# A change to a kernel

A Trainium2 kernel in raw Bass. Each change is traced through the code before it is run; then its result is given, and at the end why.

## The inputs

From the reference program:

~~~python
D_MODEL = 1024
BATCH = 1
SEQ = 512
DEPTH = 1
CHUNK = 64
Q_BLOCK = 128
EPS = 1e-6
NEG_INF = -1e30
N_ATTN_HEADS = 8
HEAD_DIM = D_MODEL // (2 * N_ATTN_HEADS)
V_HEAD_DIM = 2 * HEAD_DIM
QK_WIDTH = N_ATTN_HEADS * 2 * HEAD_DIM
ATTN_WIDTH = N_ATTN_HEADS * V_HEAD_DIM
D_RNN = (5 * D_MODEL) // 4
RNN_BLOCK = 64
N_RNN_BLOCKS = D_RNN // RNN_BLOCK
CONV_WIDTH = 4
RG_C = 8.0
N_BRANCH = 2
IN_SPLITS = (QK_WIDTH, 2 * QK_WIDTH, 2 * QK_WIDTH + ATTN_WIDTH,
             2 * QK_WIDTH + ATTN_WIDTH + D_RNN, 2 * QK_WIDTH + ATTN_WIDTH + 2 * D_RNN)
IN_COLS = 2 * QK_WIDTH + ATTN_WIDTH + 2 * D_RNN + N_BRANCH * D_MODEL
PEER_HEADS = 8
PEER_N_KEYS = 128
PEER_N_EXPERTS = PEER_N_KEYS ** 2
PEER_QDIM = 256
PEER_HALF = PEER_QDIM // 2
PEER_TOPK = 16
PEER_BLOCK = 128
MEM_LEN = 256
HEAD_DIM_2 = 64
ATTN_WIDTH_2 = D_MODEL // 2
N_Q_HEADS = ATTN_WIDTH_2 // HEAD_DIM_2
N_KV_HEADS = N_Q_HEADS // 4
Q_PER_KV = N_Q_HEADS // N_KV_HEADS
WINDOW = 128
BLOCK = 128
def setup_inputs(seed=0):
    out = dict(first_inputs(seed))
    for name, value in second_inputs(seed + 1).items():
        if name != "x":
            out[name + "_2"] = value
    return out
def setup_inputs(seed=0):
    import zlib
    import numpy as np
    out = dict(_drawn_inputs(seed))
    spreads = {}
    factors = {'b_gate': 4.836,
     'q_norm_g': 3.118,
     'k_norm_g': 2.879,
     'lambda_k2': 5.692,
     'subln_g': 2.781,
     'b_rg_a': 8.0,
     'b_rg_x': 8.0,
     'g_ffn1_2': 2.948,
     'g_mix_2': 3.229,
     'g_q_2': 8.0,
     'g_k_2': 8.0,
     'sinks_2': 200.0,
     'b_dw_2': 17.972,
     'g_conv_ln_2': 17.658,
     'b_conv_ln_2': 44.163,
     'g_mem_2': 8.0,
     'g_mq_2': 8.0,
     'g_mk_2': 8.0,
     'g_ffn2_2': 3.291}
    for name, (base, spread) in spreads.items():
        noise = np.random.default_rng([zlib.crc32(name.encode()), seed]).standard_normal(out[name].shape)
        drawn = base * np.exp(spread * noise) if base else spread * noise
        out[name] = jnp.asarray(drawn.astype(out[name].dtype))
    for name, factor in factors.items():
        out[name] = (out[name] * factor).astype(out[name].dtype)
    return out
~~~

## The kernel

This version passes the check below. Parts that the changes do not touch are left out, as marked.

~~~python
from contextlib import ExitStack
import concourse.bass as bass
from concourse import mybir
F32 = mybir.dt.float32
F32R = mybir.dt.float32r
BF16 = mybir.dt.bfloat16
U32 = mybir.dt.uint32
I32 = mybir.dt.int32
ALU = mybir.AluOpType
ACT = mybir.ActivationFunctionType
AX_X = mybir.AxisListType.X
T = 512
D = 1024
EPS = 1e-6
LAM_INIT = 0.2
INV_FREQ = [1.0, 0.1939227432012558, 0.03760603070259094, 0.007292664609849453,
            0.0014142135623842478, 0.00027424818836152554, 5.3182957344688475e-05,
            1.0313385246263351e-05]
PCOLS = {}
def _cols():
    at = 0
    for name, n in (("norm1_g", 8), ("b_gate", 16), ("q_norm_g", 1), ("k_norm_g", 1), ("subln_g", 1),
                    ("conv_w", 40), ("conv_b", 10), ("b_rg_a", 10), ("b_rg_x", 10), ("rg_lambda", 10),
                    ("norm2_g", 8), ("g_ffn1_2", 8), ("g_mix_2", 8), ("g_q_2", 1), ("g_k_2", 1),
                    ("sinks_2", 8), ("w_dw_2", 62), ("b_dw_2", 2), ("g_conv_ln_2", 2),
                    ("b_conv_ln_2", 2), ("g_mem_2", 8), ("g_mq_2", 1), ("g_mk_2", 1), ("g_ffn2_2", 8)):
        PCOLS[name] = at
        at += n
    return at
NP = _cols()
C_ID, C_ONE, C_BLK, C_IOTA, C_PERM, C_MASK2, C_MASK1, C_INVF, C_EPS, C_EPS2, C_HPI, NC_ = (
    0, 128, 256, 384, 512, 640, 896, 960, 961, 962, 963, 964)
FG = [(0, 8), (8, 8), (16, 6)]
def unit_order():
# ... lines 35 to 47 left out
    U = [("pu", i, 1024) for i in range(128)]
# ... lines 49 to 53 left out
    for g in range(16):
        for half in range(2):
            u += [("pv", (g * 2 + half) * 4 + p, 1024) for p in range(4)]
    for f in ("1", "2"):
        if f == "2":
# ... lines 59 to 68 left out
class Queue:
    def __init__(self, sem):
        self.sem, self.items, self.n, self.seen = sem, [], 0, {}
    def wait(self, toks):
        for t in toks:
            if t is None:
                continue
            sem, v = t
            if self.seen.get(id(sem), 0) < v:
                self.seen[id(sem)] = v
                self.items.append((0, sem, v))
    def put(self, f, w=(), inc=True):
        self.wait(w)
        self.items.append((1, f, inc))
        if inc:
            self.n += 1
            return (self.sem, self.n)
        return None
    def emit(self, eng):
        for kind, a, b in self.items:
            if kind == 0:
                eng.wait_ge(a, b)
            elif kind == 2:
                a(eng).then_inc(b, 16)
            elif b:
                a(eng).then_inc(self.sem, 1)
            else:
                a(eng)
class Vec(Queue):
    def tt(self, out, a, b, op, w=()):
        return self.put(lambda e: e.tensor_tensor(out, a, b, op), w)
    def ts(self, out, a, s1, s2, op0, op1=None, w=()):
        if op1 is None:
            return self.put(lambda e: e.tensor_scalar(out, a, s1, None, op0), w)
        return self.put(lambda e: e.tensor_scalar(out, a, s1, s2, op0, op1), w)
    def stt(self, out, a, s, b, op0, op1, w=()):
        return self.put(lambda e: e.scalar_tensor_tensor(out=out, in0=a, scalar=s, in1=b, op0=op0, op1=op1), w)
    def recip(self, out, a, w=()):
        return self.put(lambda e: e.reciprocal(out, a), w)
    def copy(self, out, a, w=()):
        return self.put(lambda e: e.tensor_copy(out, a), w)
    def red(self, out, a, op, w=()):
        return self.put(lambda e: e.tensor_reduce(out, a, AX_X, op), w)
    def max8(self, out, a, w=()):
        return self.put(lambda e: e.max(out, a), w)
    def idx8(self, out, m, a, w=()):
        return self.put(lambda e: e.max_index(out, m, a), w)
    def rep8(self, out, m, a, w=()):
        return self.put(lambda e: e.match_replace(out, m, a, -3.0e38), w)
    def scan(self, out, a, b, w=()):
        return self.put(lambda e: e.tensor_tensor_scan(out, a, b, 0.0, ALU.mult, ALU.add), w)
    def fill(self, out, v, w=()):
        return self.put(lambda e: e.memset(out, v), w)
# ... lines 122 to 137 left out
    def copy(self, out, a, w=()):
        return self.put(lambda e: e.activation(out, a, ACT.Copy), w)
class Ten(Queue):
    def mm(self, out, l, r, start, stop, w=(), inc=False):
        return self.put(lambda e: e.matmul(out, l, r, start=start, stop=stop, skip_group_check=True), w, inc)
    def mm3(self, out, lh, ll, rh, rl, start, stop, w=(), inc=False):
        self.mm(out, lh, rh, start, False, w)
        self.mm(out, lh, rl, False, False)
        return self.mm(out, ll, rh, False, stop, (), inc)
    def tr(self, out, a, ident, w=(), inc=False):
        return self.put(lambda e: e.transpose(out, a, ident), w, inc)
class Sync(Queue):
    def dma(self, out, a, sem, w=()):
        self.wait(w)
        self.items.append((2, lambda e: e.dma_start(out, a), sem[0]))
        sem[1] += 16
        return (sem[0], sem[1])
class Slot:
    def __init__(self, ap, sem=None):
        self.ap, self.free, self.held, self.sem = ap, (), False, sem
    def give(self, *toks):
        assert self.held
        self.held, self.free = False, toks
class Slots:
    def __init__(self, slots):
        self.slots, self.i = slots, 0
    def take(self):
        for _ in range(len(self.slots)):
            s = self.slots[self.i % len(self.slots)]
            self.i += 1
            if not s.held:
                s.held = True
                return s
        raise AssertionError("no free slot")
def f(ap):
    return ap.bitcast(F32)
def build(nc, a, out, stop_after=None, dbg=None):
    with ExitStack() as ctx:
        nsem = [0]
        def sem():
            nsem[0] += 1
            return ctx.enter_context(nc.semaphore(f"s{nsem[0]}"))
        base = 16512
        pos = [base]
        def at(name, cols, dt, offset=None, size=4):
            off = pos[0] if offset is None else offset
            t = nc.alloc_sbuf_tensor_at(name, [128, cols], dt, offset=off)
            if offset is None:
                pos[0] += (cols * size + 31) // 32 * 32
            return t, off
        NRAW, NW = 5, 5
# ... lines 189 to 206 left out
        pb = [ctx.enter_context(nc.psum_tensor(f"pb{i}", [128, 512], F32)) for i in range(8)]
        gd = nc.dram_tensor("gd", [128, 128, 512], F32).ap()
        ad = nc.dram_tensor("ad", [128, 128, 512], F32).ap()
        V, A, P, G, S = Vec(sem()), Act(sem()), Ten(sem()), Vec(sem()), Sync(sem())
        def cst(c, n):
            return cst_t[:, c:c + n]
        def prm(name, i=0, n=1):
            return prm_t[:, PCOLS[name] + i:PCOLS[name] + i + n]
        ident, ones, blk, iota = cst(C_ID, 128), cst(C_ONE, 128), cst(C_BLK, 128), cst(C_IOTA, 128)
        perm, invf, eps, eps2, hpi = cst(C_PERM, 128), cst(C_INVF, 1), cst(C_EPS, 1), cst(C_EPS2, 1), cst(C_HPI, 1)
        X = [X_t[:, 512 * k:512 * k + 512] for k in range(8)]
# ... lines 218 to 220 left out
        bank = [Slot(pb[i][:, :]) for i in range(8)]
# ... lines 222 to 227 left out
        def w_load():
            j = st["dma"]
            if j >= len(units):
                return
            name, i, n = units[j]
            r = j % NRAW
            landed[j] = S.dma(raw_t[:, r * 1024:r * 1024 + n], a[name][i, :, 0:n], wsem[r], w=raw_free[r])
            st["dma"] += 1
        def w_split():
            j = st["split"]
            if j >= len(units):
                return
            n = units[j][2]
# ... lines 241 to 252 left out
        def w_get(name, i, ahead=NW - 1):
            j = st["get"]
            assert units[j][:2] == (name, i), (units[j], name, i)
            while st["split"] < min(j + ahead, len(units)):
                w_split()
            st["get"] += 1
            hi, lo, t = parted.pop(j)
            return hi, lo, t, j
        def w_done(j, tok):
            part_free[j % NW] = (tok,)
        c_sem, p_sem, x_sem = [sem(), 0], [sem(), 0], [[sem(), 0] for _ in range(4)]
        def load_x(w=()):
            return [S.dma(X_t[:, 1024 * i:1024 * i + 1024].rearrange("p (k t) -> p k t", k=2),
                          a["x"][:, 2 * i:2 * i + 2, :], x_sem[i], w=w) for i in range(4)]
# ... lines 267 to 278 left out
        def sums(chunks, toks, lhs, b, n):
            last = None
            for k, c in enumerate(chunks):
                s = scr.take()
                t = A.act(s.ap[:, 0:n], c, ACT.Square, w=(toks[k],) + tuple(s.free))
                last = P.mm(b.ap[:, 0:n], lhs, s.ap[:, 0:n], k == 0, k == len(chunks) - 1,
                            w=(t,) + (tuple(b.free) if k == 0 else ()), inc=True)
                s.give(last)
            return last
        def rstd(b, n, width, tok, gain=1.0, bias=None):
            r = scr.take()
            t = A.act(r.ap[:, 0:n], b.ap[:, 0:n], ACT.Ln, w=(tok,) + tuple(r.free),
                      scale=gain / width, bias=eps if bias is None else bias)
            b.give(t)
            t = A.act(r.ap[:, 0:n], r.ap[:, 0:n], ACT.Exp, w=(t,), scale=-0.5)
            return r, t
        def norm(chunks, toks, gains, hi, lo, n, free=(), beside=None):
# ... lines 296 to 302 left out
            res, prev = [], None
            for k in range(len(chunks) + 1):
                if k < len(chunks):
                    s = scr.take()
                    t1 = V.stt(s.ap[:, 0:n], chunks[k], gains[k], r.ap[:, 0:n], ALU.mult, ALU.mult,
                               w=(t,) + tuple(s.free))
                    t2 = A.copy(hi[k], s.ap[:, 0:n], w=(t1,) + tuple(free))
                if prev is not None:
# ... lines 311 to 313 left out
                    res.append(t3)
                prev = (s, k, t2) if k < len(chunks) else None
            r.give(res[-1])
            return res
        def linear(name, i, b, hh, hl, toks, n=T, w=(), start=True, stop=True, kk=8, take=True):
            hi, lo, t, j = w_get(name, i)
            if take:
                assert not b.held
                b.held = True
                w = tuple(w) + tuple(b.free)
            for k in range(kk):
                last = P.mm3(b.ap[:, 0:n], hi[:, 128 * k:128 * k + 128], lo[:, 128 * k:128 * k + 128],
                             hh[k], hl[k], start and k == 0, stop and k == kk - 1,
                             w=((t,) + tuple(w) if k == 0 else ()) + (toks[k],), inc=k == kk - 1)
            w_done(j, last)
            return last
        def linear2(names, bs, hh, hl, toks):
            us = [w_get(n, i, NW - 1 - e) for e, (n, i) in enumerate(names)]
            last = [None, None]
            for k in range(8):
                for e in range(2):
                    hi, lo, t, j = us[e]
                    last[e] = P.mm3(bs[e].ap, hi[:, 128 * k:128 * k + 128], lo[:, 128 * k:128 * k + 128],
                                    hh[k], hl[k], k == 0, k == 7,
                                    w=((t,) + tuple(bs[e].free) if k == 0 else ()) + (toks[k],), inc=k == 7)
            for e in range(2):
                w_done(us[e][3], last[e])
            return last
        def linear_g(name, i, b, hh, hl, toks, n=T, cuts=(4,)):
            hi, lo, t, j = w_get(name, i)
            for k in range(8):
                if k in cuts:
                    yield
                last = P.mm3(b.ap[:, 0:n], hi[:, 128 * k:128 * k + 128], lo[:, 128 * k:128 * k + 128],
                             hh[k], hl[k], k == 0, k == 7,
                             w=((t,) + tuple(b.free) if k == 0 else ()) + (toks[k],), inc=k == 7)
            w_done(j, last)
            return last
        def yield_all(g):
            while True:
                try:
                    next(g)
                except StopIteration as e:
                    return e.value
        def parts(src, hi, lo, w=(), free=()):
            t = A.copy(hi, src, w=tuple(w) + tuple(free))
            return V.tt(lo, src, f(hi), ALU.subtract, w=(t,) + tuple(w))
# ... lines 361 to 508 left out
        def region(o, n):
            return S_t[:, o:o + n]
        def regionf(o, n):
            return ST_t[:, o:o + n]
# ... lines 513 to 533 left out
        def group_sums(sq, tok, lhs, n=T):
            b = pbank.take()
            t = P.mm(b.ap[:, 0:n], lhs, sq[:, 0:n], True, True, w=(tok,) + tuple(b.free), inc=True)
            return b, t
        def root(b, t, width, gain=1.0, bias=None, n=T):
            return rstd(b, n, width, t, gain, bias)
        def scaled(r, t, gain, xf, n=T):
            t = V.stt(xf[:, 0:n], xf[:, 0:n], gain, r.ap[:, 0:n], ALU.mult, ALU.mult, w=(t,))
            r.give(t)
            return t
        def parts_in_place(hi, lo, lof, t, w=()):
            t = A.copy(hi, lof, w=(t,) + tuple(w))
            return V.tt(lo, lof, f(hi), ALU.subtract, w=(t,))
        def raw_and_squares(b, t, xf, sqf, free, n=T):
            t1 = A.copy(xf[:, 0:n], b.ap[:, 0:n], w=(t,) + tuple(free))
            t2 = A.act(sqf[:, 0:n], b.ap[:, 0:n], ACT.Square)
            b.give(t2)
            return t2
        def rows_of(xf, t, hi, lo, n=4):
            b = pbank.take()
            for k in range(n):
                tt = P.tr(b.ap[:, 128 * k:128 * k + 128], xf[:, 128 * k:128 * k + 128], ident,
                          w=(t,) + (tuple(b.free) if k == 0 else ()), inc=k == n - 1)
            t = parts(b.ap[:, 0:128 * n], hi, lo, w=(tt,))
            b.give(t)
            return t
        ready = {}
        past = {"scores": -1, "values": -1}
        o_wait = []
        o_tok = [None] * 8
        def o_norms(b_and_r):
            for h, r, t in b_and_r:
                t = scaled(r, t, prm("subln_g"), olf[h])
                o_tok[h] = parts_in_place(oh[h], ol[h], olf[h], t)
        def o_roots():
            res = []
            while o_wait:
                h, t = o_wait.pop(0)
                b, t = group_sums(ohf[h], t, ones)
                r, t = root(b, t, 128, gain=1.0 / 0.64, bias=eps2)
                res.append((h, r, t))
            return res
        def proj():
            for h in range(8):
                i = h % 2
                q_h, q_l, k_h, k_l = qk[i]
                qf, kf = (qkf[i][1], qkf[i][0]), (qkf[i][3], qkf[i][2])
                b = pbank.take()
                t = yield from linear_g("w_in", h, b, Hh, Hl, h1)
                while past["scores"] < h - 2:
                    yield
                tq = raw_and_squares(b, t, qf[0], qf[1], qk_free[i])
                yield
                b = pbank.take()
                t = yield from linear_g("w_in", 8 + h, b, Hh, Hl, h1)
                tk = raw_and_squares(b, t, kf[0], kf[1], qk_free[i])
                yield
                bv = pbank.take()
                lv = linear_g("w_in", 16 + h, bv, Hh, Hl, h1, cuts=(2, 5))
                next(lv)
                rs = []
                for x, sq in ((tq, qf[1]), (tk, kf[1])):
                    b, t = group_sums(sq, x, blk)
                    rs.append(root(b, t, 64))
                ors = o_roots()
                next(lv)
                t1 = scaled(*rs[0], prm("q_norm_g"), qf[0])
                t2 = scaled(*rs[1], prm("k_norm_g"), kf[0])
                t1 = parts_in_place(q_h, q_l, qf[0], t1)
                t2 = parts_in_place(k_h, k_l, kf[0], t2)
                ready[h] = [t1, t2, None]
                yield
                t = yield from lv
                while past["values"] < h - 2:
                    yield
                t = A.copy(vvf[i][1], bv.ap, w=(t,) + vv_free[i])
                bv.give(t)
                o_norms(ors)
                yield
                ready[h][2] = rows_of(vvf[i][1], t, vv[i][0], vv[i][1])
        class Item:
            pass
        def first_scores(it):
            h, qb = it.h, it.qb
            while h not in ready:
                next(side)
            tq, tk = ready[h][0:2]
            q_h, q_l, k_h, k_l = qk[h % 2]
            n = it.n = 128 * (qb + 1)
            sb = sbank.take()
            for c in range(2):
                b, r = sb.ap[c].ap, slice(64 * c, 64 * c + 64)
                P.mm3(b[:, 0:n], q_h[r, 128 * qb:128 * qb + 128], q_l[r, 128 * qb:128 * qb + 128],
                      k_h[r, 0:n], k_l[r, 0:n], True, False, w=(tq, tk) + tuple(sb.free))
                t = P.mm(b[:, n - 64:n], idb_t[:, :], m1b_t[:, :], False, True, w=(masks,), inc=True)
            if qb == 3:
                qk_free[h % 2] = (t,)
                past["scores"] = h
            soft(it, sb, t, n, None)
        def soft(it, sb, tok, n, sink):
            s = it.small = small.take()
            mx, nm, sm = (s.ap[:, 4 * i:4 * i + 2] for i in range(3))
            t1 = V.red(mx[:, 0:1], sb.ap[0].ap[:, 0:n], ALU.max, w=(tok,) + tuple(s.free))
            t = V.red(mx[:, 1:2], sb.ap[1].ap[:, 0:n], ALU.max)
            if sink is None:
                t = V.ts(nm, mx, -0.125, None, ALU.mult, w=(t,))
            else:
                t = V.stt(mx, mx, 0.125, sink, ALU.mult, ALU.max, w=(t,))
                t = V.ts(nm, mx, -1.0, None, ALU.mult, w=(t,))
            it.p = []
            for c in range(2):
                p = scr.take()
                te = A.act(p.ap[:, 0:n], sb.ap[c].ap[:, 0:n], ACT.Exp, w=(t,) + tuple(p.free),
                           scale=0.125, bias=nm[:, c:c + 1], acc=sm[:, c:c + 1])
                it.p.append(p)
            sb.give(te)
            if sink is not None:
                sk_ = s.ap[:, 12:14]
                t = V.tt(sk_, sink, nm, ALU.add, w=(t,))
                te = A.act(sk_, sk_, ACT.Exp, w=(t,))
            it.t = te
        def first_weigh(it):
            rc, sm = it.small.ap[:, 16:18], it.small.ap[:, 8:10]
            n = it.n
            t = V.recip(rc, sm, w=(it.t,))
            t = V.tt(rc[:, 1:2], rc[:, 1:2], neglam, ALU.mult, w=(t,))
            p0, p1 = it.p
            t = V.ts(p1.ap[:, 0:n], p1.ap[:, 0:n], rc[:, 1:2], None, ALU.mult, w=(t,))
            t = V.stt(p0.ap[:, 0:n], p0.ap[:, 0:n], rc[:, 0:1], p1.ap[:, 0:n], ALU.mult, ALU.add, w=(t,))
            p1.give(t)
            it.small.give(t)
            it.t = t
        def first_turn(it):
            n = it.qb + 1
            for k in range(n):
                ks = slice(128 * k, 128 * k + 128)
                t = P.tr(tbank.ap[:, ks], it.p[0].ap[:, ks], ident,
                         w=(it.t,) + (tuple(tbank.free) if k == 0 else ()), inc=k == n - 1)
            it.p[0].give(t)
            d = it.d = dts.take()
            it.t = parts(tbank.ap[:, 0:128 * n], d.ap[0][:, 0:128 * n], d.ap[1][:, 0:128 * n], w=(t,),
                         free=tuple(d.free))
            tbank.free = (it.t,)
        def first_values(it):
            h, qb, i = it.h, it.qb, it.h % 2
            while ready[h][2] is None:
                next(side)
            d = it.d
            for k in range(qb + 1):
                vs = slice(128 * k, 128 * k + 128)
                t = P.mm3(obank.ap[:, 128 * qb:128 * qb + 128], vv[i][0][:, vs], vv[i][1][:, vs],
                          d.ap[0][:, vs], d.ap[1][:, vs], k == 0, k == qb,
                          w=(it.t, ready[h][2]) + (tuple(obank.free) if qb == 0 and k == 0 else ()),
                          inc=k == qb)
            d.give(t)
            if qb == 3:
                vv_free[i] = (t,)
                past["values"] = h
                t1 = A.copy(olf[h], obank.ap, w=(t, rn_last))
                t1 = A.act(ohf[h], obank.ap, ACT.Square)
                obank.free = (t1,)
                o_wait.append((h, t1))
        def pipeline(items, fns, step):
            scores, weigh, turn, values = fns
            for n in range(len(items) + 2):
                if n >= 2:
                    turn(items[n - 2])
                if 1 <= n <= len(items):
                    weigh(items[n - 1])
                if n < len(items):
                    scores(items[n])
                step()
                if n >= 2:
                    values(items[n - 2])
                step()
        side = proj()
        items = []
        for h in range(8):
            for qb in range(4):
                it = Item()
                it.h, it.qb = h, qb
                items.append(it)
        pipeline(items, (first_scores, first_weigh, first_turn, first_values), lambda: next(side, None))
        for _ in side:
            pass
        o_norms(o_roots())
        for s in sbank.slots:
            for b in s.ap:
                b.free = tuple(s.free)
        mh, ml = ([region(8192 + 512 * m, 512) for m in range(8)],
                              [region(12288 + 512 * m, 512) for m in range(8)])
        g_tok = []
        for m in range(8):
            bg, bo = bank[m % 2], bank[2 + m % 2]
            t = linear("w_in", 44 + m, bg, Hh, Hl, h1)
            s = scr.take()
            tg = A.act(s.ap, bg.ap, ACT.Sigmoid, w=(t,) + tuple(s.free), bias=prm("b_gate", m))
            bg.give(tg)
            t = linear("w_bra", m, bo, oh, ol, o_tok)
            last_bra = t
            t = V.tt(s.ap, bo.ap, s.ap, ALU.mult, w=(t, tg))
            bo.give(t)
            t = V.tt(s.ap, s.ap, X[m], ALU.add, w=(t, m_tok[m]))
            t = parts(s.ap, mh[m], ml[m], w=(t,), free=tuple(vv_free[0]) + tuple(vv_free[1]) + tuple(qk_free[1]))
            s.give(t)
            g_tok.append(t)
        x_back = load_x((g_tok[7],))
        x1 = []
        for m in range(8):
            b = bank[m % 2]
            t = linear("w_out", m, b, mh, ml, g_tok)
            t2 = V.tt(X[m], X[m], b.ap, ALU.add, w=(t, x_back[m // 2]))
            b.give(t2)
            x1.append(t2)
        last_out = t
        def finish(toks):
            tt = S.dma(out.rearrange("(k p) t -> p k t", p=128),
                       X_t[:, :].rearrange("p (k t) -> p k t", k=8), x_sem[0], w=tuple(toks))
            S.wait((tt,))
        def peer():
            h2 = norm(X, x1, [prm("norm2_g", k) for k in range(8)], Hh, Hl, T)
            ST = ST_t[:, :]
            spill = []
            ub = Slots([bank[0], bank[1]])
            G1 = Slots([bank[4], bank[5], bank[2], bank[3]])
            AHEAD, KEEP = 3, 9
            first = {}
            def u_chunks():
                for i in range(128):
                    if i == 0:
                        b, t = first["b"], first["t"]
                        for _ in range(7):
                            yield
                    else:
                        b = ub.take()
                        t = yield from linear_g("pu", i, b, Hh, Hl, h2, cuts=range(1, 8))
                    s = scr.take()
                    t = A.act(s.ap, b.ap, ACT.Gelu_apprx_tanh, w=(t,) + tuple(s.free))
                    b.give(t)
                    tt = S.dma(ad[i, :, :], s.ap, s.sem, w=(t,))
                    s.give(tt)
                    spill.append(tt)
                    yield
            qh, ql = [region(15360, 512), region(14336, 512)], [region(15872, 512), region(14848, 512)]
            q_free = [(last_out,), (last_out,)]
            vals = sm_t[:, 0:128].rearrange("p (c b k) -> p c b k", c=2, b=4)
            idxf = sm_t[:, 128:256].rearrange("p (c b k) -> p c b k", c=2, b=4)
            idxu = su_t[:, 0:128].rearrange("p (c b k) -> p c b k", c=2, b=4)
            posu = su_t[:, 128:192]
            pt = su_t[:, 192:256]
            I1, I2, TS = scr.take(), scr.take(), scr.take()
            V.wait(tuple(I1.free) + tuple(I2.free) + tuple(TS.free) + (last_out,))
            v4 = {id(z): z.ap.rearrange("p (b h k) -> p b h k", b=4, h=8) for z in (I1, I2, TS)}
            cand = ST[:, 0:1024].rearrange("p (b i j) -> p b i j", b=4, i=16)
            cand2 = ST[:, 1024:2048]
            eq = ST[:, 2048:3072].rearrange("p (b k a) -> p b k a", b=4, k=16)
            sc2 = ST[:, 3072:3200]
            pf = ST[:, 3200:3264].rearrange("p (b k) -> p b k", b=4)
            def topk():
                for h in range(8):
                    for c in range(2):
                        j = 2 * h + c
                        b = bank[2]
                        if j == 0:
                            b.held = True
                            first["b"] = ub.take()
                            t, first["t"] = linear2((("w_pq", 0), ("pu", 0)), (b, first["b"]), Hh, Hl, h2)
                        else:
                            t = linear("w_pq", j, b, Hh, Hl, h2)
                        t = parts(b.ap, qh[c], ql[c], w=(t,), free=q_free[c])
                        b.give(t)
                        yield
                        yield
                        hi, lo, wt, jj = w_get("sk", j)
                        b = bank[3]
                        assert not b.held
                        b.held = True
                        for tb in range(4):
                            ts = slice(128 * tb, 128 * tb + 128)
                            t1 = P.mm3(b.ap[:, ts], qh[c][:, ts], ql[c][:, ts], hi, lo, True, True,
                                       w=(t, wt) + (tuple(b.free) if tb == 0 else ()), inc=tb == 3)
                        w_done(jj, t1)
                        q_free[c] = (t1,)
                        for tb in range(4):
                            sc = b.ap[:, 128 * tb:128 * tb + 128]
                            v, ix = vals[:, c, tb, :], idxu[:, c, tb, :]
                            t = V.max8(v[:, 0:8], sc, w=(t1,))
                            t = V.idx8(ix[:, 0:8], v[:, 0:8], sc, w=(t,))
                            t = V.rep8(sc2, v[:, 0:8], sc, w=(t,))
                            t = V.max8(v[:, 8:16], sc2, w=(t,))
                            t = V.idx8(ix[:, 8:16], v[:, 8:16], sc2, w=(t,))
                        b.give(t)
                        yield
                    t = V.copy(idxf, idxu, w=(t,))
                    s1 = vals[:, 0, :, :].unsqueeze(3).to_broadcast([128, 4, 16, 16])
                    s2 = vals[:, 1, :, :].unsqueeze(2).to_broadcast([128, 4, 16, 16])
                    for tb in range(4):
                        t = V.tt(cand[:, tb], s1[:, tb], s2[:, tb], ALU.add, w=(t,))
                    for tb in range(4):
                        cf = ST[:, 256 * tb:256 * tb + 256]
                        c2 = cand2[:, 256 * tb:256 * tb + 256]
                        top = v4[id(TS)][:, tb, h, :]
                        pu = posu[:, 16 * tb:16 * tb + 16]
                        t = V.max8(top[:, 0:8], cf, w=(t,))
                        t = V.idx8(pu[:, 0:8], top[:, 0:8], cf, w=(t,))
                        t = V.rep8(c2, top[:, 0:8], cf, w=(t,))
                        t = V.max8(top[:, 8:16], c2, w=(t,))
                        t = V.idx8(pu[:, 8:16], top[:, 8:16], c2, w=(t,))
                        if tb % 2:
                            yield
                    it = iota[:, 0:16].unsqueeze(1).to_broadcast([128, 64, 16])
                    eq3 = ST[:, 2048:3072].rearrange("p (q a) -> p q a", q=64)
                    pf2 = ST[:, 3200:3264]
                    for c, (op, imm, dst) in enumerate(((ALU.logical_shift_right, 4, I1),
                                                        (ALU.bitwise_and, 15, I2))):
                        t = V.ts(pt, posu, imm, None, op, w=(t,))
                        t = V.copy(pf2, pt, w=(t,))
                        t = V.tt(eq3, it, pf2.unsqueeze(2).to_broadcast([128, 64, 16]), ALU.is_equal, w=(t,))
                        for tb in range(4):
                            t = V.tt(eq[:, tb], eq[:, tb],
                                     idxf[:, c, tb, :].unsqueeze(1).to_broadcast([128, 16, 16]),
                                     ALU.mult, w=(t,))
                        t = V.red(v4[id(dst)][:, :, h, :], eq, ALU.add, w=(t,))
                        state["t"] = t
                        yield
            state = {}
            def experts():
                t = state["t"]
                ts3 = TS.ap.rearrange("p (g k) -> p g k", k=16)
# ... lines 863 to 908 left out
                def put_away():
                    q, b, p = full.pop(0)
                    so = stages.slots[q // 16 % 2]
                    g = q % 16
                    t = A.copy(so.ap[:, :, 4 * g:4 * g + 4].rearrange("p i u -> p u i"),
                               b.ap.rearrange("p (u i) -> p u i", u=4), w=(p,) + tuple(so.free))
                    b.give(t)
                    so.free = ()
                    if g == 15:
                        tb = q // 16
                        t = S.dma(gd[:, :, 64 * tb:64 * tb + 64].rearrange("i p t -> p i t"), so.ap, so.sem, w=(t,))
                        so.free = (t,)
                for q in range(AHEAD):
                    rows(q)
                left = 8 * (128 - len(spill) - KEEP)
                for q in range(128):
                    if q + AHEAD < 128:
# ... lines 926 to 928 left out
                    for u in range(4):
# ... lines 930 to 934 left out
                        if u == 3:
                            o.give(p)
                            full.append((q, b, p))
                            if len(full) > 1:
                                put_away()
                        yield n
# ... lines 941 to 946 left out
            def u_steps(n):
                for _ in range(n):
                    next(uc, None)
# ... lines 950 to 961 left out
            def ga_load(p):
                s = ga[p % 4]
                S.dma(s.ap[0].rearrange("p (i t) -> p i t", i=2),
                      gd[2 * p:2 * p + 2, :, :].rearrange("i p t -> p i t"), s.sem,
                      w=tuple(s.free) + tuple(gdone) + (spill[2 * p], spill[2 * p + 1]))
                t = S.dma(s.ap[1].rearrange("p (i t) -> p i t", i=2),
                          ad[2 * p:2 * p + 2, :, :].rearrange("i p t -> p i t"), s.sem)
                loads.append((s, t))
            u_steps(8 * (124 - len(spill)))
            for p in range(4):
                ga_load(p)
# ... lines 973 to 981 left out
            def weigh(g):
                w_ = wac[g % 2]
                res = []
                for p in range(4):
                    s, t = loads.pop(0)
                    t = V.tt(s.ap[1], s.ap[0], s.ap[1], ALU.mult, w=(t,))
                    t = parts(s.ap[1], w_.ap[0][:, 1024 * p:1024 * p + 1024],
                              w_.ap[1][:, 1024 * p:1024 * p + 1024], w=(t,), free=tuple(w_.free))
                    s.free = (t,)
                    if 4 * g + p + 4 < 64:
                        ga_load(4 * g + p + 4)
                    res.append(t)
                    yield
                toks[g] = res
# ... lines 996 to 998 left out
            for g in range(16):
                nxt = weigh(g + 1) if g < 15 else iter(())
                w_ = wac[g % 2]
                for half in range(2):
                    bs = [bank[4 * half + d] for d in range(4)]
                    for b in bs:
                        assert not b.held
                        b.held = True
                    for p in range(4):
                        hi, lo, t, j = w_get("pv", (g * 2 + half) * 4 + p)
                        for i in range(2):
                            for d in range(4):
# ... lines 1011 to 1020 left out
                    for d in range(4):
                        k = 4 * half + d
                        x_last[k] = V.tt(X[k], X[k], bs[d].ap, ALU.add, w=tuple(bs[d].free) + (x_last[k],))
                        bs[d].free = (x_last[k],)
# ... lines 1025 to 1028 left out
        def u_last(q):
            return (q.sem, q.n)
# ... lines 1031 to 1097 left out
        def mixer(xt):
# ... lines 1099 to 1134 left out
            def turned_by_position(tok, xf, n7):
                t3 = P.mm(n7.ap, perm, xf, True, True, w=(tok,) + tuple(n7.free), inc=True)
                s = scr.take()
                t4 = V.tt(s.ap, n7.ap, cos_t[:, 512:1024], ALU.mult, w=(t3, rope_tok) + tuple(s.free))
                n7.give(t4)
                t2 = V.tt(xf, xf, cos_t[:, 0:512], ALU.mult, w=(t3,))
                t2 = V.tt(xf, xf, s.ap, ALU.add, w=(t2, t4))
                s.give(t2)
                return t2
# ... lines 1144 to 1148 left out
                if c == 0:
                    kt = scaled(*kr, prm("g_k_2"), klf)
                t2 = yield_all(linear_g("w_in2", 8 + c, b2, Hh, Hl, hx))
                s = scr.take()
                ts_ = A.act(s.ap, b2.ap, ACT.Sigmoid, w=(t2,) + tuple(s.free))
                b2.give(ts_)
                tp = V.tt(pad[c][:, 32:544], s.ap, b.ap, ALU.mult, w=(t, ts_) + tuple(pad_free[c]))
                b.give(tp)
                s.give(tp)
                cy.append(tp)
                if c == 0:
                    kt = turned_by_position(kt, klf, pbank.take())
                    k_tok = parts_in_place(kh, kl, klf, kt)
                    v_tok = rows_of(vlf, tv0, vh, vl)
            def q_proj(i):
                b = pbank.take()
                t = yield from linear_g("w_in2", (0, 1, 2, 3, 10, 11)[i], b, Hh, Hl, hx, cuts=(3, 6))
                qd = qs.take()
                q_h, q_l, qhf, qlf = qd.ap
                t = raw_and_squares(b, t, qlf, qhf, qd.free)
                yield
                b, t = group_sums(qhf, t, blk)
                r, t = root(b, t, 64)
                yield
                t = scaled(r, t, prm("g_q_2") if i < 4 else prm("g_mq_2"), qlf)
                yield
                if i < 4:
                    t = turned_by_position(t, qlf, pbank.take())
                    yield
                queries[i] = (qd, parts_in_place(q_h, q_l, qlf, t))
                yield
            queries = {}
            mk_tok, mv_tok = [None] * 2, [None] * 2
            def mem_keys():
                for c in range(2):
                    b, t = group_sums(mkhf[c], tmk[c], blk, n=256)
                    r, t = root(b, t, 64, n=256)
                    yield
                    t = scaled(r, t, prm("g_mk_2"), mklf[c], n=256)
                    mk_tok[c] = parts_in_place(mkh[c], mkl[c], mklf[c], t)
                    mv_tok[c] = rows_of(mvlf[c], tmk[2 + c], mvh[c], mvl[c], n=2)
                    yield
            def conv():
                toks = []
                for c in range(2):
                    y, t = ylf[4 + c], cy[c]
                    wd = [prm("w_dw_2", 31 * c + j) for j in range(31)]
                    t = V.ts(y, pad[c][:, 32:544], wd[30], prm("b_dw_2", c), ALU.mult, ALU.add,
                             w=(t, mem_done))
                    for j in range(30):
                        t = V.stt(y, pad[c][:, 2 + j:514 + j], wd[j], y, ALU.mult, ALU.add, w=(t,))
                        if j % 2:
                            yield
                    toks.append(t)
                b = pbank.take()
                for c in range(2):
                    p = P.mm(b.ap, ones, ylf[4 + c], c == 0, c == 1, w=(toks[c],) + tuple(b.free), inc=True)
                yield
                for c in range(2):
                    y = ylf[4 + c]
                    t = V.stt(y, b.ap, -1.0 / 256, y, ALU.mult, ALU.add, w=(p,))
                    toks[c] = A.act(yhf[4 + c], y, ACT.Square, w=(t, mem_done))
                b.give(t)
                yield
                b = pbank.take()
                for c in range(2):
                    p = P.mm(b.ap, ones, yhf[4 + c], c == 0, c == 1, w=(toks[c],) + tuple(b.free), inc=True)
                r, rt = root(b, p, 256)
                yield
                for c in range(2):
                    y = ylf[4 + c]
                    t = V.stt(y, y, prm("g_conv_ln_2", c), r.ap, ALU.mult, ALU.mult, w=(rt,))
                    t1 = A.act(y, y, ACT.Silu, w=(t,), bias=prm("b_conv_ln_2", c))
                    y_tok[4 + c] = parts_in_place(yh[4 + c], yl[4 + c], y, t1)
                r.give(t)
            vt = ([vh[:, 128 * k:128 * k + 128] for k in range(4)], [vl[:, 128 * k:128 * k + 128] for k in range(4)])
            def chain(*gens):
                for g in gens:
                    yield from g
            side2 = chain(mem_keys(), *(q_proj(i) for i in range(1, 6)))
            cv = conv()
            for _ in q_proj(0):
                next(cv)
            for s in sbank.slots:
                s.free = tuple(t for b in s.ap for t in b.free)
            def second_scores(it):
                i, qb = it.i, it.qb
                while i not in queries:
                    next(side2)
                qd, q_tok = queries[i]
                it.local = i < 4
                it.lo_k = 0 if not it.local or qb == 0 else 128 * (qb - 1)
                n = it.n = 256 if not it.local or qb else 128
                if it.local:
                    k2, kt2 = (kh, kl), k_tok
                else:
                    while mk_tok[i - 4] is None:
                        next(side2)
                    k2, kt2 = (mkh[i - 4], mkl[i - 4]), mk_tok[i - 4]
                sb = sbank.take()
                qs_ = slice(128 * qb, 128 * qb + 128)
                ks = slice(it.lo_k, it.lo_k + n)
                for e in range(2):
                    r = slice(64 * e, 64 * e + 64)
                    b = sb.ap[e].ap
                    t = P.mm3(b[:, 0:n], qd.ap[0][r, qs_], qd.ap[1][r, qs_], k2[0][r, ks], k2[1][r, ks],
                              True, not it.local, w=(q_tok, kt2) + tuple(sb.free), inc=not it.local)
                    if it.local:
                        t = P.mm(b[:, 0:n], idb_t[:, :], m2b_t[:, 256 - n:256], False, True,
                                 w=(masks,), inc=True)
                if qb == 3:
                    qd.give(t)
                soft(it, sb, t, n, prm("sinks_2", 2 * i, 2) if it.local else None)
            def second_weigh(it):
                rc, sm, sk_ = it.small.ap[:, 16:18], it.small.ap[:, 8:10], it.small.ap[:, 12:14]
                n, t = it.n, it.t
                if it.local:
                    t = V.tt(sm, sm, sk_, ALU.add, w=(t,))
                t = V.recip(rc, sm, w=(t,))
                for e in range(2):
                    p = it.p[e].ap[:, 0:n]
                    t1 = V.ts(p, p, rc[:, e:e + 1], None, ALU.mult, w=(t,))
                it.small.give(t1)
                it.t = t1
            def second_turn(it):
                nb = it.n // 128
                for e in range(2):
                    for k in range(nb):
                        col = 256 * e + 128 * k
                        t = P.tr(tbank.ap[:, col:col + 128], it.p[e].ap[:, 128 * k:128 * k + 128], ident,
                                 w=(it.t,) + (tuple(tbank.free) if e == 0 and k == 0 else ()), inc=True)
                    it.p[e].give(t)
                d = it.d = dts.take()
                def v2(z):
                    return z.rearrange("p (e k) -> p e k", e=2)[:, :, 0:it.n]
                it.t = parts(v2(tbank.ap), v2(d.ap[0]), v2(d.ap[1]), w=(t,), free=tuple(d.free))
                tbank.free = (it.t,)
            o_free = [tuple(obank.free)] * 2
            def second_values(it):
                i, qb, d = it.i, it.qb, it.d
                if it.local:
                    vals_, vtk = vt, v_tok
                else:
                    c = i - 4
                    vals_ = tuple([z[c][:, 128 * k:128 * k + 128] for k in range(2)] for z in (mvh, mvl))
                    vtk = mv_tok[c]
                nb = it.n // 128
                half = qb % 2
                for e in range(2):
                    ocol = 256 * half + 128 * e
                    for k in range(nb):
                        vi = it.lo_k // 128 + k
                        cs = slice(256 * e + 128 * k, 256 * e + 128 * k + 128)
                        t = P.mm3(obank.ap[:, ocol:ocol + 128], vals_[0][vi], vals_[1][vi],
                                  d.ap[0][:, cs], d.ap[1][:, cs], k == 0, k == nb - 1,
                                  w=(it.t, vtk) + o_free[half], inc=k == nb - 1)
                d.give(t)
                row = it.row
                qs_ = slice(128 * qb, 128 * qb + 128)
                A.copy(ylf[row][0:64, qs_], obank.ap[0:64, 256 * half:256 * half + 128], w=(t, mem_done))
                t = A.copy(ylf[row][64:128, qs_], obank.ap[64:128, 256 * half + 128:256 * half + 256])
                o_free[half] = (t,)
                if qb == 3:
                    y_tok[row] = parts_in_place(yh[row], yl[row], ylf[row], t, w=(mem_done,))
            items = []
            for i in range(6):
                for qb in range(4):
                    it = Item()
                    it.i, it.qb, it.row = i, qb, i if i < 4 else i + 2
                    items.append(it)
            def step2():
                next(side2, None)
                next(cv, None)
            pipeline(items, (second_scores, second_weigh, second_turn, second_values), step2)
            for _ in side2:
                pass
            for _ in cv:
                pass
            obank.free = o_free[0] + o_free[1]
            for s in sbank.slots:
                for b in s.ap:
                    b.free = tuple(s.free)
            xl = []
            for m in range(8):
                b = bank[m % 2]
                t = linear("w_out2", m, b, yh, yl, y_tok)
                t2 = V.tt(X[m], X[m], b.ap, ALU.add, w=(t, hx[7]))
                b.give(t2)
                xl.append(t2)
            return xl
        def tail():
            if stop_after == "first":
                return x1
            x2 = peer()
            if stop_after == "peer":
                return x2
            x3 = ffn("1", "g_ffn1_2", x2, before_mixer())
            if stop_after == "ffn1":
                return x3
            x4 = mixer(x3)
            if stop_after == "mix":
                return x4
            return ffn("2", "g_ffn2_2", x4)
        finish(tail())
        block = ctx.enter_context(nc.Block())
        @block.sync
        def _(eng):
            S.emit(eng)
        @block.scalar
        def _(eng):
            A.emit(eng)
        @block.vector
        def _(eng):
            V.emit(eng)
        @block.gpsimd
        def _(eng):
            G.emit(eng)
        @block.tensor
        def _(eng):
            P.emit(eng)
def _layout(inputs):
    import numpy as np
    z = {k: np.asarray(v) for k, v in inputs.items()}
    f32 = np.float32
    def tiles(w):
        k, n = w.shape
        return np.ascontiguousarray(
            w.reshape(k // 128, 128, n // 128, 128).transpose(2, 1, 0, 3).reshape(n // 128, 128, k))
    def cols(v):
        v = v.reshape(-1)
        if v.size < 128:
            v = np.tile(v, 128 // v.size)
        return v.reshape(-1, 128).T
    d = {}
    d["x"] = np.ascontiguousarray(z["x"][0].T.reshape(8, 128, T).transpose(1, 0, 2))
    d["mem"] = np.ascontiguousarray(z["mem_2"][0].T.reshape(8, 128, 256).transpose(1, 0, 2))
    d["pos"] = np.ascontiguousarray(np.broadcast_to(z["positions_2"][0], (128, T)))
    d["lambdas"] = np.ascontiguousarray(np.broadcast_to(np.concatenate(
        [z[n][0] for n in ("lambda_q1", "lambda_k1", "lambda_q2", "lambda_k2")]), (128, 256)))
    d["w_in"] = tiles(z["w_in"][0])
    wa, wx = z["w_rg_a"][0], z["w_rg_x"][0]
    rg = np.zeros((10, 128, 256), f32)
    for c in range(10):
        for j, w in enumerate((wa, wx)):
            rg[c, 0:64, 128 * j:128 * j + 64] = w[2 * c]
            rg[c, 64:128, 128 * j + 64:128 * j + 128] = w[2 * c + 1]
    d["w_rg"] = rg
    d["w_brr"] = np.ascontiguousarray(
        tiles(z["w_br_rnn"][0]).reshape(8, 128, 2, 640).transpose(0, 2, 1, 3).reshape(16, 128, 640))
    d["w_bra"] = tiles(z["w_br_attn"][0])
    d["w_out"] = tiles(z["w_out"][0])
    d["w_pq"] = tiles(z["w_peer_q"][0])
    d["sk"] = np.ascontiguousarray(z["peer_sub_keys"][0].reshape(16, 128, 128).transpose(0, 2, 1))
    d["pu"] = np.ascontiguousarray(
        z["peer_u"][0].reshape(128, 128, 8, 128).transpose(0, 3, 2, 1).reshape(128, 128, 1024))
    d["pv"] = np.ascontiguousarray(
        z["peer_v"][0].reshape(16, 4, 2, 128, 2, 512).transpose(0, 4, 1, 3, 2, 5).reshape(128, 128, 1024))
    for fo, nm in (("1", "ffn1"), ("2", "ffn2")):
        d["wg" + fo] = tiles(z[f"w_{nm}_gate_2"][0])
        d["wu" + fo] = tiles(z[f"w_{nm}_up_2"][0])
        wd = tiles(z[f"w_{nm}_down_2"][0])
        full = np.zeros((24, 128, 1024), f32)
        for gi, (first, n) in enumerate(FG):
            full[8 * gi:8 * gi + 8, :, 0:128 * n] = wd[:, :, 128 * first:128 * (first + n)]
        d["wd" + fo] = full
    w2 = z["w_in_2"][0]
    order = [h for c in range(4) for h in (c, c + 4)]
    q2 = w2[:, 0:512].reshape(D, 8, 64)[:, order].reshape(D, 512)
    d["w_in2"] = tiles(np.concatenate([q2, w2[:, 512:]], axis=1))
    wo = z["w_out_2"][0]
    d["w_out2"] = tiles(np.concatenate([wo[0:512].reshape(8, 64, D)[order].reshape(512, D), wo[512:]], axis=0))
    d["w_mkv"] = tiles(z["w_mem_kv_2"][0])
    p = np.zeros((128, NP), f32)
    def setc(name, v):
        p[:, PCOLS[name]:PCOLS[name] + v.shape[1]] = v
    for n in ("norm1_g", "b_gate", "q_norm_g", "k_norm_g", "subln_g", "conv_b", "b_rg_a", "b_rg_x", "rg_lambda",
              "norm2_g", "g_ffn1_2", "g_mix_2", "g_q_2", "g_k_2", "b_dw_2", "g_conv_ln_2", "b_conv_ln_2",
              "g_mem_2", "g_mq_2", "g_mk_2", "g_ffn2_2"):
        setc(n, cols(z[n][0]))
    setc("conv_w", z["conv_w"][0].T.reshape(10, 128, 4).transpose(1, 0, 2).reshape(128, 40))
    setc("w_dw_2", z["w_dw_2"][0].T.reshape(2, 128, 31).transpose(1, 0, 2).reshape(128, 62))
    setc("sinks_2", np.broadcast_to(z["sinks_2"][0][order], (128, 8)))
    d["prm"] = p
    c = np.zeros((128, NC_), f32)
    i = np.arange(128)
    c[:, C_ID:C_ID + 128] = np.eye(128)
    c[:, C_ONE:C_ONE + 128] = 1
    c[:, C_BLK:C_BLK + 128] = (i[:, None] // 64) == (i[None, :] // 64)
    c[:, C_IOTA:C_IOTA + 128] = i[None, :]
    for b in (0, 64):
        for j in range(8):
            c[b + j + 8, C_PERM + b + j] = -1
            c[b + j, C_PERM + b + j + 8] = 1
            c[b + j, C_INVF] = c[b + j + 8, C_INVF] = INV_FREQ[j]
    c[:, C_MASK2:C_MASK2 + 128] = np.where(i[None, :] > i[:, None], 0, -1e30)
    c[:, C_MASK2 + 128:C_MASK2 + 256] = np.where(i[None, :] <= i[:, None], 0, -1e30)
    c[0:64, C_MASK1:C_MASK1 + 64] = -1e30
    c[:, C_EPS] = EPS
    c[:, C_EPS2] = EPS / 0.64
    c[:, C_HPI] = np.pi / 2
    d["cst"] = c
    return d
def kernel(**inputs):
    import numpy as _np
    import concourse.bacc as _bacc
    from concourse import mybir as _mybir
    from concourse.bass_utils import run_bass_kernel_spmd as _run
    nc = _bacc.Bacc("TRN2", target_bir_lowering=False, num_devices=1)
    arrays, args = {}, {}
    for name, v in _layout(inputs).items():
        v = _np.ascontiguousarray(v)
        arrays[f"in_{name}"] = v
        args[name] = nc.dram_tensor(f"in_{name}", v.shape, _mybir.dt.from_np(v.dtype), kind="ExternalInput").ap()
    out = nc.dram_tensor("out_x", (D, T), F32, kind="ExternalOutput").ap()
# ... lines 1463 to 1466 left out
~~~

## The check

Each version is built for the chip and then run in the instruction-level simulator with its race detector on. The run must end, and the outputs must be finite and agree with the reference within bounds. A version can fail by a data race, a semaphore race, a deadlock, NaN or inf, wrong values, a read of memory that it has not written, or a refusal by the build. The simulator fills memory that was never written with NaN and refuses most reads of bytes that still belong to an earlier tile.

## Change 1, to the kernel above

~~~diff
--- before.py
+++ after.py
@@ -695,16 +695,16 @@
                 o_wait.append((h, t1))
         def pipeline(items, fns, step):
             scores, weigh, turn, values = fns
-            for n in range(len(items) + 2):
-                if n >= 2:
+            for n in range(len(items) + 3):
+                if 2 <= n <= len(items) + 1:
                     turn(items[n - 2])
                 if 1 <= n <= len(items):
                     weigh(items[n - 1])
                 if n < len(items):
                     scores(items[n])
                 step()
-                if n >= 2:
-                    values(items[n - 2])
+                if n >= 3:
+                    values(items[n - 3])
                 step()
         side = proj()
         items = []
~~~

### Trace

1. The diff has two hunks' worth of effect, both in `pipeline`.
   - Loop bound `len(items) + 3` with `2 <= n <= len(items) + 1`: `turn` keeps its old trips, and one trip is added at the end.
   - `values(items[n - 3])` under `n >= 3`: `values` of an item now runs one trip after its `turn`. Touched: `dts` slots, `obank`, `vv`, `past["values"]`, `o_wait`, `ready`, `o_free`. Both pipelines (32 items and 24 items) use it.

2. Coverage of items. With 24 items n runs 0..26. `turn` runs for n=2..25 (items 0..23) and `values` for n=3..26 (items 0..23). With 32 items, n=34 handles item 31. No item is lost, and no index goes out of range.

3. Does `dts.take()` run out? Trip 3 runs `turn(1)`, taking a second slot while item 0 still holds its own; `values(0)` then gives it back. Trip 4 `turn(2)` finds item 0's slot free. Two slots are enough. The slot count is in left-out lines, so the printed code shows only the need for two. Reuse is guarded: `d.give(t)` passes the PE token, and `parts(..., free=tuple(d.free))` waits for it.

4. Can `side` spin for ever? `proj` for head h holds at `while past["values"] < h - 2`. At trip n=4(h+1), where scores need `ready[h+1]`, values have run up to item n-4=4h, so head h-1 is complete and the gate h-2 is open. The scores gate needs head h-1 scored at that time, which holds. `ready[h][2]` is fetched by `next(side)` inside `first_values`, with head h-2 already past. The loops end.

5. Do more `scr` slots stay held through `o_roots`? `proj` has six plain yields per head against eight steps. `ready[h]` is set about trip 4h-3. Head h-3 finished values at trip 4(h-3)+6=4h-6, and head h-2 finishes at 4h-2. So one entry is popped per head, as formerly, and heads 5, 6, 7 remain for the final `o_norms(o_roots())`. No growth.

6. First pipeline, `obank`. ACT reads it only at qb=3, through `A.copy(olf[h], obank.ap...)` and the Square. Then `obank.free = (t1,)`, and the next qb=0 matmul waits on that. Matmuls of qb 1..3 meet no reader. `vv_free[i]` is set from the last PE token before `proj` reads it. This pipeline is ordered.

7. Second pipeline, `obank`. Each item writes `ocol = 256 * half + 128 * e`, half=qb%2, and ACT copies that half out. The next item writes the other half, and its wait is `(it.t, vtk) + o_free[half]`, where `o_free[half]` belongs to the item two back. Both halves lie in one 512-column fp32 tensor, which is one 2 KiB bank. What orders item m's matmuls after ACT's read for item m-1?
   - Before: the ACT order was copies of `values(m-1)`, then `A.copy(hi...)` inside `turn(m)`. `it.t` is the V token behind that copy. ScalarE is strict FIFO, so `it.t` implied the read was finished.
   - After: trip m+2 runs `turn(m)` first and `values(m-1)` later. The token `it.t` of item m precedes the ACT copies of item m-1, so it says nothing about them.

8. Does another PE wait close it? Last trips by hand: trip 25 runs `turn(23)`, then `values(22)` (half 0), whose two ACT copies read obank columns 0..127 and 128..255 and set `o_free[0]`. Trip 26 has no turn, weigh or scores. `values(23)` (half 1) waits on `it.t` from `turn(23)`, on `mv_tok[1]`, and on `o_free[1]` from item 21. All of these precede the item 22 copies.

9. Could the steps between them supply a wait? After its seven resumes beside `q_proj(0)`, `conv` has about 26 yields left of 33. `side2` has about 4+7+7+7+6+6=37. Each gets two resumes per trip, so both are empty by about trip 19, and the steps in trips 25 and 26 emit nothing. Nothing orders the two engines there. Middle trips may gain order from `q_proj` or weight splits, whose lines are partly left out; the last trips do not need them.

10. Is this a conflict when the columns differ? The PE writes all 128 partitions at columns 256..511 while ACT reads partitions 0..63 and 64..127 at columns 0..255. The Trainium skill's PSUM page states that TensorE writing while ScalarE reads one bank × quadrant collides even on disjoint columns, and that guarding must go by bank. PE's waits are already met when item 22's matmuls finish, which is just when ACT starts reading, so overlap is likely in time as well.

11. Other places: `ylf[row]` is written by ACT in order, `qd.give(t)` stays in scores, `tbank.free` stays in turn, and the merge `obank.free = o_free[0] + o_free[1]` covers later users. These hold.

12. Ranking: the unordered PE write against the ACT read on `obank` in the second pipeline is the fault found. The remaining doubts are the unseen `dts` count and whether the detector treats disjoint columns of a bank as a conflict. The forecast is a data race on the PSUM bank.

Verdict before the run: it fails with a data race (chance of passing: 27 in 100).

### Result

The version failed with a data race.

~~~text
PsumBankConflict: PSUM bank conflict (core 0): PE WRITE(pb7) and the earlier Activation READ(pb7) both use PSUM bank 7, partitions 0-31, and nothing orders them: the earlier instruction is Activation instruction #1359 and engine PE is only synchronized with Activation instructions through #1354.
Prior Instruction I-4682 : ACT Activation wait:S[s3]>=1070 out=[dt.float32@ST_55_set+4224:[[16384, 64], [1, 128]]] in=[dt.float32@pb7_set+256:[[512, 64], [1, 128]], 0, 1, 0] func=ActivationFunctionType.Copy  update:S[s2]++1
Current Instruction I-25367 :  PE Matmult out=[dt.float32@pb7_set:[[512, 128], [1, 128]]] in=[dt.float32r@S_54_set+14336:[[16384, 128], [1, 128]], dt.float32r@S_54_set+9344:[[16384, 128], [1, 128]]] start_tensor_calc=True stop_tensor_calc=False tile_size=(128, 128) tile_position=(0, 0) 
~~~

## Trying a fix

Step 7 found this fault. The message shows the opposite parity to step 8: PE writes `pb7` from column 0, half 0, while Activation #1359 reads from column 256, half 1. PE is synchronized only through #1354. The repair must make PE wait for both halves' readers.

~~~diff
--- before.py
+++ after.py
@@ -1302,5 +1302,5 @@
                         t = P.mm3(obank.ap[:, ocol:ocol + 128], vals_[0][vi], vals_[1][vi],
                                   d.ap[0][:, cs], d.ap[1][:, cs], k == 0, k == nb - 1,
-                                  w=(it.t, vtk) + o_free[half], inc=k == nb - 1)
+                                  w=(it.t, vtk) + o_free[0] + o_free[1], inc=k == nb - 1)
                 d.give(t)
                 row = it.row
~~~

The other entry of `o_free` holds the previous item's second ACT copy, whose completion also covers the first copy in ACT order. Those copies need only the previous item's PE results and are queued before the new matmuls, so no cycle arises. The delayed `values` remains. No slot or space is added. A later conflict resting on left-out lines could still be hidden, but the printed token chains make that unlikely. Chance of passing: 90 in 100.

The patched version passed the check.

The run confirms the missing order and accepts the wait on both entries of `o_free`; the patched version was not run on a chip. This cures the fault and keeps `values` one trip later. It gives up the unguarded overlap with the preceding item's copies. The first of those copies has `w=(t, mem_done)`. No cycle follows, since the run ended.

## Why change 1 failed

The deciding rule is exclusion by bank × quadrant, from the Trainium skill's PSUM page: a TensorE write and a ScalarE read collide even at disjoint columns, and the reader can get wrong data. Before the change, the `A.copy(hi, ...)` of `turn(m)` stood behind the copies of `values(m-1)`, so `it.t` covered them. A chip would be harmed whenever the two accesses overlap in time; not run.

The trace in hindsight. Step 7 decided it: the lost order through `it.t`, with `o_free[half]` two items back.

Steps 8 and 9 proved the gap for the last items, yet the reported pair has the halves the other way round, so it is an earlier pair. Step 9's "Middle trips may gain order" did not protect that pair.

Step 10's "overlap is likely in time" is a guess that no run tested. The first result settles that the checker counts disjoint columns of a bank. Step 3 left the `dts` count open; the patched version keeps that schedule and passes.

To carry over. When a pipeline stage is delayed past another stage, list which accesses of different engines to a shared PSUM bank, reads and writes alike, were ordered only through that other stage's token. Check the waits by bank and quadrant, not by the half of the bank an item uses.
